# A change to a kernel

A Trainium2 kernel in Tile. Each change is traced through the code before it is run; then its result is given, and at the end why.

## The inputs

From the reference program:

~~~python
D_MODEL = 2048
BATCH = 1
SEQ = 128
DEPTH = 2
DEC_BATCH = 1
DEC_SEQ = 128
PAST_LEN = 128
GRID_W = 64
A_WIDTH = 1024
A_HEADS = 8
A_DK = A_WIDTH // A_HEADS
A_DV = A_WIDTH // A_HEADS
B_WIDTH = 1024
B_GROUPS = 4
B_CHUNK = 128
C_GROUPS = 4
SCAN_CHUNK = 64
D_FF = 5632
CONV_W = 3
N_HGRN_LAYERS = (DEPTH + 1) // 2
IN_WIDTH_0 = 5 * A_WIDTH + 2 * B_WIDTH
IN_SPLITS = (A_WIDTH, 2 * A_WIDTH, 3 * A_WIDTH, 4 * A_WIDTH, 5 * A_WIDTH, 5 * A_WIDTH + B_WIDTH)
EPS = 1e-6
kernel_name = 'hybrid_hgrn2_gmlp_fnet_convffn_diffusion_step'
_first_inputs = setup_inputs
_narrow_inputs = setup_inputs
~~~

The reference program's inputs, by name, type and shape:

~~~text
x_prompt: float32 [1, 128, 2048]
x_sample: float32 [1, 128, 2048]
state_l0_hgrn: float32 [1, 2, 8, 128, 128]
c: float32 [1, 2048]
c_ctx: float32 [2048]
mod_w_0: float32 [2048, 12288]
mod_b_0: float32 [12288]
norm1_0: float32 [2048]
w_in_0: float32 [2048, 7168]
hgrn_lb: float32 [2, 2, 1024]
hgrn_gnorm_0: float32 [128]
gmlp_vnorm_0: float32 [1024]
gmlp_ws_0: float32 [4, 128, 128]
gmlp_bs_0: float32 [4, 128]
w_out_0: float32 [2048, 2048]
norm2_0: float32 [2048]
ffn_up_0: float32 [2048, 11264]
ffn_conv_w_0: float32 [3, 11264]
ffn_conv_b_0: float32 [11264]
ffn_down_0: float32 [5632, 2048]
mod_w_1: float32 [2048, 12288]
mod_b_1: float32 [12288]
norm1_1: float32 [2048]
w_out_1: float32 [2048, 2048]
norm2_1: float32 [2048]
ffn_up_1: float32 [2048, 11264]
ffn_conv_w_1: float32 [3, 11264]
ffn_conv_b_1: float32 [11264]
ffn_down_1: float32 [5632, 2048]
final_norm: float32 [2048]
~~~

## The kernel

This version passes the check below. Parts that the changes do not touch are left out, as marked.

~~~python
from collections import deque
from contextlib import ExitStack
import numpy as np
import concourse.bass as bass
import concourse.tile as tile
from concourse import mybir
from concourse._compat import with_exitstack
F32 = mybir.dt.float32
F32R = mybir.dt.float32r
U8 = mybir.dt.uint8
AF = mybir.ActivationFunctionType
ALU = mybir.AluOpType
PSUM = bass.MemoryType.PSUM
P = 128
D = 2048
KD = D // P
T = 256
# ... lines 18 to 34 stand in the diff
SLOT_B = (0, 1, 2, 3, 12, 13, 14, 15)
SLOT_A = (4, 5, 6, 7, 8, 9, 10, 11)
class Stream:
    def __init__(self, nc, raw_pool, hl_pool):
        self.nc, self.hl_pool = nc, hl_pool
        self.pools = {"raw": raw_pool}
        self.order = {"raw": [], "early": []}
        self.steps = []
        self.units = []
        self.bg = deque()
        self.tails = deque()
        self.soon = deque()
        self.flags = set()
    def unit(self, ap, steps, pool="raw"):
        u = len(self.units)
        self.units.append([ap, len(steps), None, pool, len(self.order[pool])])
        self.order[pool].append(u)
        for s in steps:
            s["u"] = u
            self.steps.append(s)
    def call(self, fn):
        self.steps.append(dict(kind="call", fn=fn))
    def run(self):
        nc = self.nc
        todo = [s for s in self.steps if s["kind"] == "main"]
        state = dict(split=0, dma=0)
        def loads():
            while state["dma"] < len(self.units):
                u = self.units[state["dma"]]
                before = u[4] - RAW_BUFS
# ... lines 65 to 71 stand in the diff
            loads()
        def split_next():
            s = todo[state["split"]]
            if s["u"] >= state["dma"]:
                return False
            raw = self.units[s["u"]][2]
# ... lines 78 to 89 left out
        done = 0
        loads()
        for s in self.steps:
            if s["kind"] == "call":
                s["fn"]()
            elif s["kind"] == "ahead":
                while state["split"] < done + s["n"] and split_next():
                    pass
            elif s["kind"] == "raw":
                loaded(s)
                s["fn"](self.units[s["u"]][2])
# ... lines 101 to 109 stand in the diff
                while "w" not in s:
                    if not split_next():
                        self.soon.popleft()()
                if s["pre"]:
                    s["pre"]()
                s["fn"](*s.pop("w"))
# ... lines 116 to 131 left out
    def hurry(self):
        while self.soon:
            self.soon.popleft()()
# ... lines 135 to 141 left out
def backbone_kernel(ctx: ExitStack, tc: tile.TileContext, a: dict):
    nc = tc.nc
    const = ctx.enter_context(tc.tile_pool(name="const", bufs=1))
    raw_pool = ctx.enter_context(tc.tile_pool(name="raw", bufs=RAW_BUFS))
    hl_pool = ctx.enter_context(tc.tile_pool(name="hl", bufs=HL_BUFS))
# ... lines 147 to 153 stand in the diff
        return acc_pool.tile([P, 512], F32, tag="acc", name="acc")
    X = const.tile([P, KD, T], F32, name="X")
    H = const.tile([P, KD, 512], F32R, name="H")
    held = {}
    late = {}
# ... lines 159 to 173 stand in the diff
    st = Stream(nc, raw_pool, hl_pool)
    def open_g0():
        held["G0"] = const.tile([P, 16, 512], F32R, tag="g0", name="G0")
    def g0(i):
        return held["G0"][:, i]
# ... lines 179 to 211 stand in the diff
        nc.scalar.activation(out=lbt, in_=lbt, func=AF.Exp)
        nc.vector.tensor_add(out=top, in0=lbt[:, 0], in1=lbt[:, 1])
        nc.vector.reciprocal(out=top, in_=top)
        nc.vector.tensor_mul(out=lb[:, 0], in0=lbt[:, 0], in1=top)
# ... lines 216 to 264 stand in the diff
        if mod_todo:
            _, ap, step = mod_todo.popleft()
            st.unit(ap, [step])
# ... lines 268 to 276 left out
    def add_square(t):
        if t == 0:
            stat["late"] = []
        if t >= 12:
            sq = late["pool"].tile([P, T], F32, tag="sq4", name="sq4", bufs=4)
# ... lines 282 to 284 left out
        sq = tmp.tile([P, T], F32, tag="sq", name="sq")
# ... lines 286 to 315 left out
    def sum_tokens(x, first, last):
        if first:
            stat["ps"] = misc()
        for g in range(2):
            nc.tensor.matmul(
                stat["ps"][:, g : g + 1],
                lhsT=x[:, g * P : (g + 1) * P],
                rhs=ones[:, 0:1],
                start=(first and g == 0),
# ... lines 325 to 335 stand in the diff
            ps = misc()
            across(ps, d)
            nc.scalar.copy(out=rstd, in_=ps[:, 0:T])
        return rows
    def set_amul(gain, sec, k0=0, n=KD):
        nc.vector.scalar_tensor_tensor(
            out=amul[:, :, k0 : k0 + n],
            in0=mods[:, sec, :, k0 : k0 + n],
            scalar=1.0,
            in1=vec(gain + k0, n).unsqueeze(1).to_broadcast([P, 2, n]),
            op0=ALU.add,
            op1=ALU.mult,
        )
    def put_norm(gain, sec=None, ahead=HL_BUFS):
        rows = []
        def sums():
            st.flush()
            if sec is not None:
                set_amul(gain, sec)
            parts = [ssum] + stat["late"]
# ... lines 356 to 366 stand in the diff
        n = src.shape[-1]
        nc.scalar.copy(out=out[:, 0:n], in_=src)
        nc.vector.tensor_tensor(
            out=out[:, n : 2 * n], in0=src, in1=out[:, 0:n].bitcast(F32), op=ALU.subtract
        )
    def make_h(kt, shift):
        h = tmp.tile([P, T], F32, tag="h", name="h")
        (nc.vector if kt < 2 else nc.gpsimd).tensor_tensor(
            out=h, in0=X[:, kt], in1=rstd, op=ALU.mult
        )
        for g in range(2):
            s = slice(g * P, (g + 1) * P)
            nc.vector.tensor_scalar(
                out=h[:, s],
                in0=h[:, s],
                scalar1=amul[:, g, kt : kt + 1],
                scalar2=mods[:, shift, g, kt : kt + 1],
                op0=ALU.mult,
                op1=ALU.add,
            )
        split(H[:, kt], h)
# ... lines 388 to 395 left out
    def t_products(ps, wh, wl, rhs, kts, first, last):
        for j in range(4):
            b, jj = divmod(j, 2)
            c = slice(j * P, (j + 1) * P)
            for i, kt in enumerate(kts):
                for n, (w, xs) in enumerate(((wh, HI), (wh, LO), (wl, HI))):
                    nc.tensor.matmul(
# ... lines 403 to 407 left out
                        skip_group_check=True,
                    )
    def n_products(ps, wh, wl, rhs, kts, first, last):
        for g in range(2):
            hi, lo = slice(g * P, (g + 1) * P), slice(T + g * P, T + (g + 1) * P)
            for i, kt in enumerate(kts):
                for n, (xs, w) in enumerate(((hi, wh), (hi, wl), (lo, wh))):
                    nc.tensor.matmul(
                        ps[g][:, :],
                        lhsT=rhs(kt)[:, xs],
                        rhs=w[:, i, :],
                        start=(kt == first and n == 0),
                        stop=(kt == last and n == 2),
# ... lines 421 to 427 stand in the diff
                    ps.clear()
                    ps.extend(acc() for _ in range(2))
                products(ps, wh, wl, rhs, kts, first, last)
                if kts[1] == last:
                    end(ps)
            steps.append(
                dict(kind="main", half=half, fn=fn, pre=(lambda kts=kts: pre(kts)) if pre else None)
            )
        st.unit(ap, steps)
    def put_group(weight, index, nk, products, rhs, end, pre=None, after=None):
        ps = []
# ... lines 439 to 443 left out
    def hk(kt):
        return H[:, kt]
    def put_mixers():
        cur = {}
        class sp:
            @staticmethod
            def tile(*args, **kw):
                return held["mixers"].tile(*args, **{"bufs": 1, **kw})
        def begin():
# ... lines 453 to 458 stand in the diff
            "p (b w d h t) -> p b w d h t", b=2, w=2, d=2, h=2
        )
        def store(out, ps, spill, func, queue=st.bg, front=False):
            for b in range(2):
                o = out[:, b * 512 : (b + 1) * 512]
                if spill is not None:
                    nc.vector.tensor_tensor(out=o, in0=ps[b], in1=spill[:, b], op=ALU.add)
                else:
                    nc.scalar.activation(out=o, in_=ps[b], func=func or AF.Copy)
            if spill is not None and func is not None:
                todo = (lambda: nc.scalar.activation(out=out, in_=out, func=func), None)
                if front:
                    queue.extendleft(reversed(todo))
                else:
                    queue.extend(todo)
        def end_z(pair):
            def end(ps, spill=None):
# ... lines 476 to 501 left out
            def end(ps, spill=None):
                if block:
                    st.until(("uses", name))
                t = cur[name] = sp.tile([P, 4, T], F32, tag=name, name=name)
                cur[name + " block"] = block
                store(t.rearrange("p j t -> p (j t)"), ps, spill, func, st.bg if name == "q" else st.tails, name == "ga")
            return end
        def end_v(block):
            def end(ps, spill=None):
                if block:
                    st.until(("uses", "v"))
                v = cur["v"] = sp.tile([P, 2, 512], F32, tag="v", name="v")
                store(v.rearrange("p g n -> p (g n)"), ps, spill, None)
                queue_pair(2 * block)
# ... lines 516 to 523 left out
        def queue_head(pair, hh, pt):
# ... lines 525 to 529 left out
            scale = float(P) ** -0.5
# ... lines 531 to 536 left out
            def part(g, d):
                return slice((2 * g + d) * P, (2 * g + d + 1) * P)
            def scan():
                s0 = alloc("s0", [P, 2, P])
                nc.scalar.dma_start(out=s0, in_=a["s0"][h])
                B = alloc("B", [P, 2, T])
                for d in range(2):
# ... lines 544 to 550 stand in the diff
                        op1=ALU.add,
                    )
            def diffs():
                Dt, E = alloc("D", [P, 2, T]), alloc("E", [P, 2, T])
                for d in range(2):
                    b = chunks(t["B"][:, d])
                    ref, end = (31, 32)[d], (63, 0)[d]
# ... lines 558 to 574 left out
            def scaled():
                nc.gpsimd.tensor_tensor(out=t["D"], in0=K, in1=t["D"], op=ALU.mult)
                nc.gpsimd.tensor_tensor(out=t["E"], in0=K, in1=t["E"], op=ALU.mult)
                for d in range(2):
                    nc.vector.scalar_tensor_tensor(
                        out=Z[:, d], in0=q, scalar=scale, in1=Z[:, d], op0=ALU.mult, op1=ALU.mult
                    )
                for d in range(2):
                    nc.vector.scalar_tensor_tensor(
                        out=K[:, d], in0=q, scalar=scale, in1=t["B"][:, d], op0=ALU.mult, op1=ALU.mult
# ... lines 585 to 591 stand in the diff
                        nc.tensor.transpose(kt[:, part(g, d)], t["E"][:, d, s], ident)
                        for ch in range(2):
                            o0 = 64 * ch
                            e, l = (0, 32) if d == 0 else (32, 0)
                            for j0, jn, i0 in ((0, 64, l), (e, 32, e)):
                                j0, i0 = o0 + j0, o0 + i0
                                nc.tensor.matmul(
                                    ps[j0 : j0 + jn, part(g, d).start + i0 : part(g, d).start + i0 + 32],
                                    lhsT=t["D"][:, d, g * P + j0 : g * P + j0 + jn],
                                    rhs=Z[:, d, g * P + i0 : g * P + i0 + 32],
                                    start=True,
# ... lines 603 to 609 stand in the diff
                S1 = alloc("S1", [P, 4, P])
                S2 = alloc("S2", [P, 2, P])
                for g in range(2):
# ... lines 613 to 620 left out
                for d in range(2):
                    end = (63, 0)[d]
                    first, second = 64 * d + end, 64 * (1 - d) + end
# ... lines 624 to 665 left out
                t["sq"] = tmp.tile([P, T], F32, tag="sq", name="osq")
# ... lines 667 to 708 left out
        def end_vb(block):
            def end(ps, spill=None):
# ... lines 711 to 716 left out
                def stats(g):
                    vv = vvs[g]
                    vs = sp.tile([P, 2], F32, tag="vs", name="vs", bufs=2)
                    for i in range(2):
                        sq = tmp.tile([P, T], F32, tag="h", name="vsq")
# ... lines 722 to 729 left out
                def mix(i):
                    m = misc()
                    gi = 2 * block + i
                    for ct in range(2):
                        for g in range(2):
                            c0 = i * T + ct * P
                            o0 = ct * T + g * P
# ... lines 737 to 743 stand in the diff
                    for ct in range(2):
                        j = 2 * i + ct
                        b8 = 4 * block + j
                        y = tmp.tile([P, T], F32, tag="h", name="y")
                        for g in range(2):
                            nc.vector.scalar_tensor_tensor(
# ... lines 750 to 756 stand in the diff
                        nc.gpsimd.tensor_tensor(out=y, in0=y, in1=u4[:, j], op=ALU.mult)
                        split(g0(SLOT_B[b8]), y)
                for f, i in ((stats, 0), (stats, 1), (mix, 0), (mix, 1)):
                    st.tails.extend((lambda f=f, i=i: f(i), None))
                st.flag(("uses", "u"), st.tails)
            return end
# ... lines 763 to 770 left out
        spill = const.tile([P, N_SPILL, 2, 512], F32, tag="g0", name="spill")
        pss = [[] for _ in range(N_SPILL)]
        def to_spill(i, first):
            def end(ps):
                for b in range(2):
                    if first:
                        nc.scalar.copy(out=spill[:, i, b], in_=ps[b])
                    else:
                        nc.vector.tensor_tensor(
# ... lines 780 to 818 stand in the diff
                for j in range(4):
                    t = 4 * cg + j
                    for g in range(2):
                        s = slice(g * P, (g + 1) * P)
                        z = ps[j // 2][:, (j % 2) * T + g * P : (j % 2) * T + (g + 1) * P]
                        nc.vector.scalar_tensor_tensor(
                            out=X[:, t, s],
                            in0=z,
                            scalar=mods[:, sec, g, t : t + 1],
                            in1=X[:, t, s],
                            op0=ALU.mult,
                            op1=ALU.add,
                        )
                    if square:
                        add_square(t)
            put_group(
# ... lines 835 to 839 left out
                end,
                None,
                after if cg == 0 else None,
# ... lines 843 to 857 stand in the diff
                    c[:, P:T].rearrange("p (r t) -> p r t", r=2),
                    z[:, P:T].rearrange("p (r t) -> p r t", r=2),
                    64,
# ... lines 861 to 872 stand in the diff
            return c
        base_up = 0
# ... lines 875 to 881 stand in the diff
                    zs, cv = [], {}
                    for b in range(2):
                        z = late["pool"].tile([P, 2, T], F32, tag="z", name="z", bufs=3)
                        nc.scalar.copy(out=z.rearrange("p j t -> p (j t)"), in_=ps[b])
                        zs += [z[:, 0], z[:, 1]]
                    def task(j):
                        cv[j] = conv(zs[j], tile0 + 2 * gi + j % 2 + (NFT if j >= 2 else 0))
                    def gate(j):
# ... lines 890 to 896 stand in the diff
                    a["up"][layer],
                    base_up,
                    KD,
# ... lines 900 to 932 stand in the diff
            ab = late["pool"].tile([P, 512], F32, tag="z", name="ab", bufs=3)
            a3 = late["pool"].tile([P, P], F32, tag="a3", name="a3")
            nc.scalar.copy(out=ab[:, 0:256], in_=ps[:, 0:256])
            nc.gpsimd.memset(ab[:, 256:257], 0.0)
            nc.scalar.copy(out=ab[:, 257:512], in_=ps[:, 257:512])
# ... lines 938 to 940 left out
        def stage2(n, ab, a3):
            cg, g = divmod(n, 2)
            y = misc()
            for i, (l, r, sgn) in enumerate(
                (
                    (ab[:, 0:128], ab[:, 256:384], 1),
                    (ab[:, 128:256], ab[:, 384:512], 1),
                    (a3, ab[:, 256:384], 2),
                    (ab[:, 128:256], ab[:, 384:512], 2),
# ... lines 950 to 957 stand in the diff
            nc.vector.tensor_tensor(
                out=held["G0"][:, 4 * cg : 4 * cg + 4, T + g * P : T + (g + 1) * P],
                in0=yv,
                in1=out_h.bitcast(F32),
                op=ALU.subtract,
            )
        def fn():
            st.flush()
            prev = None
            for kt in range(4):
                make_h(kt, 6)
            for n in range(9):
                now = stage1(n) if n < 8 else None
                for kt in range(2 * n + 4, min(KD, 2 * n + 6)):
                    make_h(kt, 6)
                if prev:
                    stage2(n - 1, *prev)
                prev = now
        st.call(fn)
    def finish():
        for kt in range(KD):
            if kt % 3 < 2:
                nc.vector.scalar_tensor_tensor(
                    out=X[:, kt], in0=X[:, kt], scalar=vec(C_FIN + kt), in1=rstd, op0=ALU.mult, op1=ALU.mult
                )
            else:
                nc.scalar.mul(X[:, kt], X[:, kt], vec(C_FIN + kt))
                nc.gpsimd.tensor_tensor(out=X[:, kt], in0=X[:, kt], in1=rstd, op=ALU.mult)
            if kt % 2 == 1:
                eng = nc.sync if kt % 4 == 1 else nc.scalar
                eng.dma_start(out=a["out_y"][:, kt - 1 : kt + 1], in_=X[:, kt - 1 : kt + 1])
# ... lines 989 to 1009 stand in the diff
    def reload_x():
        st.flush()
        phase.close()
        open_late()
        nc.scalar.dma_start(out=X, in_=a["x"])
    put_projection(a["w_out"][0], KD, g0, 2, True, after=reload_x)
# ... lines 1016 to 1028 left out
    put_norm(None, ahead=0)
    st.call(finish)
    st.run()
def _host(inputs):
# ... lines 1033 to 1035 left out
    def units(w, order):
        k, n = w.shape[0], len(order)
        w = w[:, order].reshape(k // 512, 4, P, n // 512, 512)
        return np.ascontiguousarray(w.transpose(3, 0, 2, 1, 4)).reshape(-1, P, 2048)
    a = {}
    cst = []
    for l in range(2):
# ... lines 1043 to 1051 stand in the diff
    a["cond"] = np.stack([per_channel(x["c_ctx"]), per_channel(x["c"][0])], 1)
    a["cst"] = np.concatenate(cst, 1)
    assert a["cst"].shape == (P, N_CST)
    a["x"] = np.concatenate(
        [x[n][0].reshape(P, KD, P).transpose(2, 1, 0) for n in ("x_prompt", "x_sample")], 2
    )
    a["s0"] = x["state_l0_hgrn"][0].transpose(1, 2, 0, 3)
    a["wsT"] = x["gmlp_ws_0"].transpose(2, 0, 1)
    a["bs"] = np.broadcast_to(x["gmlp_bs_0"][None], (P, 4, P))
    plain = np.arange(D)
    mod = []
# ... lines 1063 to 1069 stand in the diff
    A = 1024
    order = []
    for b in range(2):
# ... lines 1073 to 1081 left out
    rows = np.empty(D, np.int64)
# ... lines 1083 to 1091 left out
    ups, downs = [], []
    for l in range(2):
        order = []
        for i in range(NFT // 2):
# ... lines 1096 to 1103 stand in the diff
    same = (j // 64) == (i // 64)
    fwd, bwd = same & (j <= i), same & (j >= i)
    a["cmask"] = np.concatenate([fwd, bwd, fwd, bwd], 1).astype(np.float32)
    ang = 2 * np.pi * ((j * i) % P) / P
    a["pos"] = (np.stack([np.cos(ang), -np.sin(ang), np.sin(ang)], 1) / 256).astype(np.float32)
# ... lines 1109 to 1124 left out
    for name, shape in _OUTS.items():
# ... lines 1126 to 1133 left out
~~~

## The check

Each version is built for the chip and then run in the instruction-level simulator with its race detector on. The run must end, and the outputs must be finite and agree with the reference within bounds. A version can fail by a data race, a semaphore race, a deadlock, NaN or inf, wrong values, a read of memory that it has not written, or a refusal by the build. The simulator fills memory that was never written with NaN and refuses most reads of bytes that still belong to an earlier tile. Tile gives a tile its slot at its first write; tiles of one tag take their slots in the order in which the code first writes them, while other ready work may be reordered; a deadlock over slots is found when the kernel is built.

## Change 1, to the kernel above

~~~diff
--- before.py
+++ after.py
@@ -18,17 +18,19 @@
 HEADS = 8
 FF = 5632
 NFT = FF // P
-HALF_TILES = (24, 20)
+CUTS = (16, 16, 12)
 EPS = 1e-6
 N_SPILL = 7
+CHUNKS = (2, 2, 4, 4, 4)
 RAW_BUFS = 4
 HL_BUFS = 3
 ACC_BUFS = 4
-MISC_BUFS = 4
+FILL = (2, 2)
+DVE_MODS = {44,45,46,47}
+MISC_BUFS = 3
 C_N1, C_N2, C_FIN = (0, 32), (16, 48), 64
 C_MODB = 80
-C_CW = C_MODB + 2 * 96
-C_LB = C_CW + 2 * 88 * 4
+C_LB = C_MODB + 2 * 96
 C_GN = C_LB + 32
 C_VN = C_GN + 1
 N_CST = C_VN + 8
@@ -65,7 +67,7 @@
                 if before >= 0 and self.units[self.order[u[3]][before]][1]:
                     break
                 u[2] = self.pools[u[3]].tile([P, 2048], F32, tag=u[3], name=u[3])
-                nc.sync.dma_start(out=u[2], in_=u[0])
+                nc.sync.dma_start(out=u[2][:, : u[0].shape[-1]], in_=u[0])
                 state["dma"] += 1
         def used(s):
             self.units[s["u"]][1] -= 1
@@ -101,9 +103,11 @@
                 used(s)
             elif s["kind"] == "pieces":
                 loaded(s)
-                pieces = s["fn"](self.units[s["u"]][2])
+                pieces, end = s["fn"](self.units[s["u"]][2])
                 self.soon.extend(pieces[:-1])
                 self.soon.append(lambda f=pieces[-1], s=s: (f(), used(s)))
+                if end:
+                    self.soon.append(end)
             else:
                 while state["split"] < min(len(todo), done + HL_BUFS) and split_next():
                     pass
@@ -147,7 +151,10 @@
     tmp = ctx.enter_context(tc.tile_pool(name="tmp", bufs=2))
     acc_pool = ctx.enter_context(tc.tile_pool(name="acc", bufs=ACC_BUFS, space=PSUM))
     misc_pool = ctx.enter_context(tc.tile_pool(name="misc", bufs=MISC_BUFS, space=PSUM))
+    mod_pool = ctx.enter_context(tc.tile_pool(name="modacc", bufs=1, space=PSUM))
     phase = ExitStack()
+    def mod_bank():
+        return mod_pool.tile([P, 512], F32, tag="modacc", name="modacc")
     def misc():
         return misc_pool.tile([P, 512], F32, tag="misc", name="misc")
     def acc():
@@ -159,15 +166,10 @@
     cst = const.tile([P, N_CST], F32, name="cst")
     mods = const.tile([P, 12, 2, KD], F32, name="mods")
     amul = const.tile([P, 2, KD], F32, name="amul")
-    cs = const.tile([P, KD, 32], F32, name="cs")
-    bsb = const.tile([P, 4, P], F32, name="bsb")
-    wsT = const.tile([P, 4, P], F32, name="wsT")
+    cs = const.tile([P, KD, 35], F32, name="cs")
+    unit = const.tile([P, 40], F32, name="unit")
     ident = const.tile([P, P], F32, name="ident")
-    pos = const.tile([P, 3, P], F32, name="pos")
     ones = const.tile([P, P], F32, name="ones")
-    cmask = const.tile([P, 512], U8, name="cmask")
-    smask = const.tile([P, T], F32, name="smask")
-    zeros = const.tile([P, P], F32R, name="zeros")
     lb = const.tile([P, 2, 2, HEADS], F32, name="lb")
     ssum = const.tile([P, T], F32, name="ssum")
     rstd = const.tile([P, T], F32, name="rstd")
@@ -179,33 +181,20 @@
     def vec(c, n=1):
         return cst[:, c : c + n]
     def setup():
-        cond = tmp.tile([P, 2, KD], F32, tag="cond", name="cond", bufs=1)
+        early = st.pools["early"]
+        cond = early.tile([P, 2, KD], F32, tag="cond", name="cond", bufs=1)
         nc.sync.dma_start(out=cond, in_=a["cond"])
-        nc.scalar.dma_start(out=cst[:, :C_CW], in_=a["cst"][:, :C_CW])
-        for i in range(2):
-            nc.scalar.dma_start(out=X[:, 8 * i : 8 * i + 8], in_=a["x"][:, 8 * i : 8 * i + 8])
-        nc.scalar.dma_start(out=ident, in_=a["ident"])
+        nc.sync.dma_start(out=cst, in_=a["cst"])
+        nc.sync.dma_start(out=ident, in_=a["ident"])
+        for i in range(4):
+            nc.sync.dma_start(out=X[:, 4 * i : 4 * i + 4], in_=a["x"][:, 4 * i : 4 * i + 4])
         nc.gpsimd.memset(cs, 0.0)
         nc.gpsimd.memset(ones, 1.0)
-        for g in range(2):
-            nc.scalar.activation(out=cs[:, :, g], in_=cond[:, g], func=AF.Silu)
-    cm = []
-    def load_mixers():
-        for t, name in ((cst[:, C_CW:], "cst"), (wsT, "wsT"), (pos, "pos"), (bsb, "bs")):
-            src = a[name][:, C_CW:] if name == "cst" else a[name]
-            nc.scalar.dma_start(out=t, in_=src)
-        cm.append(tmp.tile([P, 512], F32, tag="cm", name="cm", bufs=1))
-        nc.scalar.dma_start(out=cm[0], in_=a["cmask"])
-    def setup_mixers():
-        nc.gpsimd.tensor_copy(out=cmask, in_=cm[0])
-        nc.gpsimd.tensor_scalar(
-            out=zeros, in0=ident, scalar1=0.0, scalar2=None, op0=ALU.mult
-        )
-        nc.gpsimd.memset(smask, 1.0)
-        nc.gpsimd.memset(smask.rearrange("p (c t) -> p c t", t=64)[:, :, 0:1], 0.0)
+        nc.gpsimd.memset(unit, 0.0)
+        nc.gpsimd.memset(unit[:, 8:9], 1.0)
         raw_lb = vec(C_LB, 32).rearrange("p (d j h) -> p d j h", d=2, j=2)
-        top = tmp.tile([P, 2, HEADS], F32, tag="lbtop", name="top", bufs=1)
-        lbt = tmp.tile([P, 2, 2, HEADS], F32, tag="lbt", name="lbt", bufs=1)
+        top = early.tile([P, 2, HEADS], F32, tag="lbtop", name="top", bufs=1)
+        lbt = early.tile([P, 2, 2, HEADS], F32, tag="lbt", name="lbt", bufs=1)
         nc.vector.tensor_max(out=top, in0=raw_lb[:, :, 0], in1=raw_lb[:, :, 1])
         for j in range(2):
             nc.vector.tensor_sub(out=lbt[:, j], in0=raw_lb[:, :, j], in1=top)
@@ -216,49 +205,151 @@
         nc.vector.tensor_scalar(
             out=lb[:, 1], in0=lb[:, 0], scalar1=-1.0, scalar2=1.0, op0=ALU.mult, op1=ALU.add
         )
-    def mod_bias(s, cg):
-        b = C_MODB + 16 * s + 4 * cg
-        return vec(b, 4).unsqueeze(1).to_broadcast([P, 2, 4])
-    def mod_on_pe(s, cg):
+        for g in range(2):
+            nc.scalar.activation(out=cs[:, :, 3 + 4 * g], in_=cond[:, g], func=AF.Silu)
+        for i in range(4):
+            sq = early.tile([P, 4 * T], F32, tag="xsq", name="xsq", bufs=2)
+            x4 = X[:, 4 * i : 4 * i + 4].rearrange("p k t -> p (k t)")
+            nc.scalar.activation(out=sq, in_=x4, func=AF.Square)
+            nc.vector.tensor_add(out=sq[:, 0:512], in0=sq[:, 0:512], in1=sq[:, 512:1024])
+            if i == 0:
+                nc.vector.tensor_add(out=ssum, in0=sq[:, 0:T], in1=sq[:, T:512])
+            else:
+                for k in range(2):
+                    nc.vector.tensor_add(out=ssum, in0=ssum, in1=sq[:, k * T : (k + 1) * T])
+        sum_tokens(ssum, True, True)
+        norm_rows()()
+    mx = {}
+    def setup_mixers(pool):
+        for name, shape in (("wsT", [P, 4, P]), ("bs", [P, 4, P]), ("cmask", [P, 512])):
+            t = mx[name] = pool.tile(shape, F32, tag=name, name=name)
+            nc.sync.dma_start(out=t, in_=a[name])
+        t = mx["mask"] = pool.tile([P, 512], U8, tag="mask", name="mask")
+        nc.gpsimd.tensor_copy(out=t, in_=mx["cmask"])
+        t = mx["zeros"] = pool.tile([P, P], F32R, tag="zeros", name="zeros")
+        nc.gpsimd.tensor_scalar(out=t, in0=ident, scalar1=0.0, scalar2=None, op0=ALU.mult)
+        t = mx["starts"] = pool.tile([P, T], F32, tag="starts", name="starts")
+        nc.gpsimd.memset(t, 1.0)
+        nc.gpsimd.memset(t.rearrange("p (c t) -> p c t", t=64)[:, :, 0:1], 0.0)
+    def mod_close(ps, n, rows, store):
+        ms = tmp.tile([P, 512], F32, tag="ms", name="ms")
+        nc.scalar.copy(out=ms[:, : n * P], in_=ps[:, : n * P])
+        def close():
+            col = misc()
+            for c in range(n):
+                cc = slice(c * P, (c + 1) * P)
+                nc.tensor.transpose(col[:, cc], ms[:, cc], ident)
+            store(col[:, : n * P].rearrange("p (c j r) -> p r c j", j=4, r=32)[:, 0:rows])
+        st.soon.append(close)
+    def mod_first(kt0, n):
         ps = []
-        def unit(u):
+        width = n * P
+        per = 2048 // width
+        steps = KD // per
+        def store(col):
+            out = mods[:, 0:2, :, kt0 : kt0 + n]
+            for g in range(2):
+                nc.vector.tensor_reduce(
+                    out=out[:, :, g], in_=col[:, 4 * g : 4 * g + 2], op=ALU.add, axis=mybir.AxisListType.X
+                )
+            bias = vec(C_MODB, 32).rearrange("p (s k) -> p s k", s=2)[:, :, kt0 : kt0 + n]
+            for g in range(2):
+                nc.vector.tensor_tensor(out=out[:, :, g], in0=out[:, :, g], in1=bias, op=ALU.add)
+        def unit(s, u):
             def fn(raw):
-                if u == 0:
-                    st.hurry()
-                    ps.append(misc())
+                if s == 0 and u == 0:
+                    ps.append(mod_bank())
+                for k in range(per):
+                    j = k % 4
+                    nc.tensor.matmul(
+                        ps[0][32 * j : 32 * j + 32, :width],
+                        lhsT=cs[:, per * u + k, 3 - s : 35 - s],
+                        rhs=raw[:, width * k : width * (k + 1)],
+                        start=(s == 0 and u == 0 and k < 4),
+                        stop=(s == 1 and u == steps - 1 and k >= per - 4),
+                    )
+                if s == 1 and u == steps - 1:
+                    mod_close(ps[0], n, 8, store)
+            return fn
+        i0 = kt0 * 2
+        for s in range(2):
+            for u in range(steps):
+                yield a["mod0"][i0 + s * steps + u], [dict(kind="raw", fn=unit(s, u))]
+    def mod_section(s):
+        ps = []
+        begun = set()
+        left = [4]
+        def add(j, cols, w, x, last=False):
+            if not ps:
+                ps.append(mod_bank())
+            nc.tensor.matmul(
+                ps[0][32 * j : 32 * j + 32, cols],
+                lhsT=w,
+                rhs=x,
+                start=j not in begun,
+                stop=last,
+                skip_group_check=True,
+            )
+            begun.add(j)
+        def done():
+            left[0] -= 1
+            if not left[0]:
+                mod_close(ps[0], 4, 8, store)
+        def store(col):
+            out = mods[:, s].rearrange("p g (r c) -> p (g r) c", c=4)
+            nc.vector.tensor_reduce(out=out, in_=col, op=ALU.add, axis=mybir.AxisListType.X)
+            nc.vector.tensor_tensor(
+                out=mods[:, s],
+                in0=mods[:, s],
+                in1=vec(C_MODB + 16 * s, 16).unsqueeze(1).to_broadcast([P, 2, KD]),
+                op=ALU.add,
+            )
+        def on_pe(cg, u):
+            def fn(raw):
                 for j in range(4):
-                    nc.tensor.matmul(
-                        ps[0][32 * j : 32 * j + 32, :],
-                        lhsT=cs[:, 4 * u + j, :],
-                        rhs=raw[:, 512 * j : 512 * j + 512],
-                        start=(u == 0),
-                        stop=(u == 3),
-                    )
-                if u < 3:
-                    return
-                ms = tmp.tile([P, 512], F32, tag="ms", name="ms", bufs=1)
-                nc.scalar.copy(out=ms, in_=ps[0])
-                def close():
-                    col = misc()
-                    for c in range(4):
-                        cc = slice(c * P, (c + 1) * P)
-                        nc.tensor.transpose(col[:, cc], ms[:, cc], ident)
-                    out = mods[:, s, :, 4 * cg : 4 * cg + 4]
-                    nc.vector.tensor_reduce(
-                        out=out,
-                        in_=col.rearrange("p (c j r) -> p r c j", j=4, r=32)[:, 0:2],
-                        op=ALU.add,
-                        axis=mybir.AxisListType.X,
-                    )
-                    nc.vector.tensor_tensor(out=out, in0=out, in1=mod_bias(s, cg), op=ALU.add)
-                st.soon.append(close)
+                    w = cs[:, 4 * u + j, 3 - cg : 35 - cg]
+                    add(j, slice(0, 512), w, raw[:, 512 * j : 512 * j + 512], u == 3)
+                if u == 3:
+                    done()
             return fn
-        return [dict(kind="raw", fn=unit(u)) for u in range(4)]
+        def on_dve(cg, u, acc):
+            def piece(raw, k):
+                if not acc:
+                    acc.append(tmp.tile([P, 2, 512], F32, tag="macc", name="macc", bufs=2))
+                w = raw[:, 512 * k : 512 * k + 512]
+                for g in range(2):
+                    o, c = acc[0][:, g], cs[:, 4 * u + k, 3 + 4 * g : 4 + 4 * g]
+                    if u == 0 and k == 0:
+                        nc.vector.tensor_scalar_mul(o, w, c)
+                    else:
+                        nc.vector.scalar_tensor_tensor(
+                            out=o, in0=w, scalar=c, in1=o, op0=ALU.mult, op1=ALU.add
+                        )
+            def finish():
+                for j in range(4):
+                    g, cols = j // 2, slice(256 * (j % 2), 256 * (j % 2) + 256)
+                    r = 4 * g + cg
+                    add(j, cols, unit[:, 8 - r : 40 - r], acc[0][:, g, cols], True)
+                done()
+            def fn(raw):
+                out = [lambda k=k: piece(raw, k) for k in range(4)]
+                return out, finish if u == 3 else None
+            return fn
+        for cg in range(4):
+            acc = []
+            dve = 4 * s + cg in DVE_MODS
+            for u in range(4):
+                f = dict(kind="pieces", fn=on_dve(cg, u, acc)) if dve else dict(kind="raw", fn=on_pe(cg, u))
+                yield s, a["mod"][16 * (s - 2) + 4 * cg + u], f
+    def split_half(raw, h):
+        w = [late["pool"].tile([P, 2, 512], F32R, tag=t, name=t) for t in ("mh", "ml")]
+        r = raw[:, h * 1024 : (h + 1) * 1024].rearrange("p (k n) -> p k n", k=2)
+        nc.scalar.copy(out=w[0], in_=r)
+        nc.vector.tensor_tensor(out=w[1], in0=r, in1=w[0].bitcast(F32), op=ALU.subtract)
+        return w
     def mod_units():
         for s in range(2, 12):
-            for cg in range(4):
-                for u, step in enumerate(mod_on_pe(s, cg)):
-                    yield s, a["mod"][16 * s + 4 * cg + u], step
+            yield from mod_section(s)
     mod_todo = deque(mod_units())
     mod_rate = [0.0, 0.0]
     def put_mod():
@@ -325,11 +416,6 @@
                 stop=(last and g == 1),
                 skip_group_check=True,
             )
-    def first_square(t):
-        sq = tmp.tile([P, T], F32, tag="sq", name="sq")
-        nc.scalar.activation(out=ssum if t == 0 else sq, in_=X[:, t], func=AF.Square)
-        if t > 0:
-            nc.gpsimd.tensor_tensor(out=ssum, in0=ssum, in1=sq, op=ALU.add)
     def norm_rows():
         d = spread(rsqrt_mean(stat["ps"][:, 0:2], D, 2))
         def rows():
@@ -356,11 +442,11 @@
             for i, x in enumerate(parts):
                 sum_tokens(x, i == 0, i == len(parts) - 1)
             rows.append(norm_rows())
-        for _ in range(2):
+        for _ in range(FILL[0]):
             put_mod()
         st.steps.append(dict(kind="ahead", n=ahead))
         st.call(sums)
-        for _ in range(2):
+        for _ in range(FILL[1]):
             put_mod()
         st.call(lambda: rows[0]())
     def split(out, src):
@@ -421,7 +507,7 @@
                     )
     def put_unit(ap, kt0, first, last, products, rhs, ps, end, pre=None):
         steps = []
-        for half in range(2):
+        for half in range(ap.shape[-1] // 1024):
             kts = (kt0 + 2 * half, kt0 + 2 * half + 1)
             def fn(wh, wl, kts=kts):
                 if kts[0] == first:
@@ -453,6 +539,7 @@
             st.hurry()
             early.close()
             held["mixers"] = phase.enter_context(tc.tile_pool(name="mixers", bufs=1))
+            setup_mixers(held["mixers"])
             cur["p"] = sp.tile([P, 512], F32, tag="p", name="ptile")
             nc.gpsimd.memset(cur["p"], 0.0)
         zk = X.rearrange("p k t -> p (k t)").rearrange(
@@ -544,7 +631,7 @@
                     step = 1 if d == 0 else -1
                     nc.vector.tensor_tensor_scan(
                         out=B[:, d, ::step],
-                        data0=smask,
+                        data0=mx["starts"],
                         data1=Z[:, d, ::step],
                         initial=0.0,
                         op0=ALU.mult,
@@ -585,7 +672,7 @@
                     )
             def scores():
                 ps, kt = misc(), misc()
-                nc.tensor.matmul(ps[:, :], lhsT=zeros, rhs=H[:, 0], start=True, stop=True)
+                nc.tensor.matmul(ps[:, :], lhsT=mx["zeros"], rhs=H[:, 0], start=True, stop=True)
                 for g in range(2):
                     for d in range(2):
                         s = slice(g * P, (g + 1) * P)
@@ -603,7 +690,7 @@
                                     stop=True,
                                     skip_group_check=True,
                                 )
-                nc.vector.copy_predicated(out=cur["p"], mask=cmask, data=ps)
+                nc.vector.copy_predicated(out=cur["p"], mask=mx["mask"], data=ps)
                 nc.scalar.copy(out=alloc("KT", [P, 512]), in_=kt)
             def states():
                 u = misc(), misc()
@@ -737,7 +824,7 @@
                             nc.tensor.matmul(
                                 m[:, o0 : o0 + P],
                                 lhsT=vvs[g][:, c0 : c0 + P],
-                                rhs=wsT[:, gi, :],
+                                rhs=mx["wsT"][:, gi, :],
                                 start=True,
                                 stop=True,
                             )
@@ -750,7 +837,7 @@
                                 out=y[:, g * P : (g + 1) * P],
                                 in0=m[:, ct * T + g * P : ct * T + (g + 1) * P],
                                 scalar=vec(C_VN + b8),
-                                in1=bsb[:, gi],
+                                in1=mx["bs"][:, gi],
                                 op0=ALU.mult,
                                 op1=ALU.add,
                             )
@@ -780,39 +867,38 @@
                             out=spill[:, i, b], in0=ps[b], in1=spill[:, i, b], op=ALU.add
                         )
             return end
-        for s in range(4):
-            waiting = deque(first_mods(s + 1)) if s < 3 else deque()
-            if s == 3:
+        kt0 = 0
+        for s, n in enumerate(CHUNKS):
+            final = s == len(CHUNKS) - 1
+            waiting = deque() if final else deque(mod_first(kt0 + n, CHUNKS[s + 1]))
+            every = -(-len(waiting) // (N_SPILL - 2))
+            if final:
                 st.call(begin)
             for i in range(N_SPILL):
                 products, end = order[i]
-                done = to_spill(i, s == 0) if s < 3 else lambda ps, i=i, end=end: end(ps, spill[:, i])
-                put_unit(
-                    a["w_in"][4 * i + s], 4 * s, 4 * s, 4 * s + 3, products, hk, pss[i], done
+                done = (
+                    (lambda ps, i=i, end=end: end(ps, spill[:, i])) if final else to_spill(i, s == 0)
                 )
-                if s == 2 and i == 0:
-                    st.call(load_mixers)
-                if s == 3 and i == 0:
-                    st.call(setup_mixers)
-                for _ in range(2 if i in (1, 2, 3) else 1):
+                ap = a["w_in"][4 * i + kt0 // 4]
+                if n == 2:
+                    ap = ap[:, 512 * (kt0 % 4) : 512 * (kt0 % 4) + 1024]
+                put_unit(ap, kt0, kt0, kt0 + n - 1, products, hk, pss[i], done)
+                for _ in range(every):
                     if waiting:
                         st.unit(*waiting.popleft(), pool="early")
                         if not waiting:
-                            st.call(lambda s=s: st.soon.extend(stage_h(s + 1)))
-                if s == 3:
+                            st.call(lambda k=kt0 + n, m=CHUNKS[s + 1]: st.soon.extend(stage_h(k, m)))
+                if final:
                     share_mods()
             assert not waiting
+            kt0 += n
         st.call(open_g0)
         for i in range(N_SPILL, len(order)):
             products, end = order[i]
             put_group(a["w_in"], 4 * i, KD, products, hk, end)
-    def first_mods(cg):
-        for s in range(2):
-            for u, step in enumerate(mod_on_pe(s, cg)):
-                yield a["mod"][16 * s + 4 * cg + u], [step]
-    def stage_h(s):
-        out = [lambda: set_amul(C_N1[0], 1, 4 * s, 4)]
-        return out + [lambda kt=kt: make_h(kt, 0) for kt in range(4 * s, 4 * s + 4)]
+    def stage_h(kt0, n):
+        out = [lambda: set_amul(C_N1[0], 1, kt0, n)]
+        return out + [lambda kt=kt: make_h(kt, 0) for kt in range(kt0, kt0 + n)]
     def put_projection(weight, nk, rhs, sec, square, base=0, after=None):
         for cg in range(4):
             def end(ps, cg=cg):
@@ -843,15 +929,18 @@
             )
     def open_late():
         late["pool"] = ctx.enter_context(tc.tile_pool(name="late", bufs=2))
-        late["G1"] = late["pool"].tile([P, 8, 512], F32R, name="G1", bufs=1)
+        late["cw"] = late["pool"].tile([P, 2 * 88 * 4], F32, name="cw", bufs=1)
+        nc.sync.dma_start(out=late["cw"], in_=a["cw"])
+        late["pos"] = late["pool"].tile([P, 3, P], F32, name="pos", bufs=1)
+        nc.sync.dma_start(out=late["pos"], in_=a["pos"])
     def put_ffn(layer):
-        def gk(i):
-            return g0(i) if i < 16 else late["G1"][:, i - 16]
-        cw0 = C_CW + layer * 88 * 4
+        cw0 = layer * 88 * 4
+        def tap(c):
+            return late["cw"][:, c : c + 1]
         def conv(z, ft):
             c = late["pool"].tile([P, T], F32, tag="c", name="c", bufs=5)
             w = cw0 + 4 * ft
-            nc.scalar.activation(out=c, in_=z, func=AF.Identity, scale=vec(w + 1), bias=vec(w + 3))
+            nc.scalar.activation(out=c, in_=z, func=AF.Identity, scale=tap(w + 1), bias=tap(w + 3))
             views = [
                 (c[:, 0:P], z[:, 0:P], P),
                 (
@@ -861,12 +950,12 @@
                 ),
             ]
             for co, zi, n in views:
-                for tap, o, i in ((0, slice(1, n), slice(0, n - 1)), (2, slice(0, n - 1), slice(1, n))):
+                for i, to, of in ((0, slice(1, n), slice(0, n - 1)), (2, slice(0, n - 1), slice(1, n))):
                     nc.vector.scalar_tensor_tensor(
-                        out=co[..., o],
-                        in0=zi[..., i],
-                        scalar=vec(w + tap),
-                        in1=co[..., o],
+                        out=co[..., to],
+                        in0=zi[..., of],
+                        scalar=tap(w + i),
+                        in1=co[..., to],
                         op0=ALU.mult,
                         op1=ALU.add,
                     )
@@ -875,7 +964,7 @@
         base_down = 0
         tile0 = 0
         pre = pre_h(6 * layer + 3)
-        for half, nt in enumerate(HALF_TILES):
+        for part, nt in enumerate(CUTS):
             for gi in range(nt // 2):
                 def end(ps, gi=gi, tile0=tile0):
                     st.flush()
@@ -890,7 +979,7 @@
                         sg = late["pool"].tile([P, T], F32, tag="sg", name="sg", bufs=2)
                         nc.scalar.activation(out=sg, in_=cv[j], func=AF.Silu)
                         nc.gpsimd.tensor_tensor(out=sg, in0=sg, in1=cv[j + 2], op=ALU.mult)
-                        split(gk(2 * gi + j), sg)
+                        split(g0(2 * gi + j), sg)
                     for f, j in ((task, 0), (task, 2), (gate, 0), (task, 1), (task, 3), (gate, 1)):
                         st.bg.extend((lambda f=f, j=j: f(j), None))
                 put_group(
@@ -900,33 +989,28 @@
                     t_products,
                     hk,
                     end,
-                    pre if half == 0 and gi == 0 else None,
+                    pre if part == 0 and gi == 0 else None,
                 )
                 base_up += 4
             put_mods_through(6 * layer + 5)
-            put_projection(a["down"][layer], nt, gk, 6 * layer + 5, half == 1, base_down)
+            put_projection(a["down"][layer], nt, g0, 6 * layer + 5, part == 2, base_down)
             base_down += nt
             tile0 += nt
     def put_fourier():
+        d = []
         def dft(raw):
-            raw = raw.rearrange("p (k n) -> p k n", k=4)
-            d = late["G1"]
-            nc.scalar.copy(out=d[:, 4:8], in_=raw)
-            nc.vector.tensor_tensor(
-                out=d[:, 0:4], in0=raw, in1=d[:, 4:8].bitcast(F32), op=ALU.subtract
-            )
+            d.extend(split_half(raw, h) for h in range(2))
         st.unit(a["dft"], [dict(kind="raw", fn=dft)])
         def stage1(n):
             cg, g = divmod(n, 2)
             ps = acc()
             hi, lo = slice(g * P, (g + 1) * P), slice(T + g * P, T + (g + 1) * P)
-            d = late["G1"]
             for k in range(4):
-                for m, (xs, w) in enumerate(((hi, 4), (lo, 4), (hi, 0))):
+                for m, (xs, w) in enumerate(((hi, 0), (lo, 0), (hi, 1))):
                     nc.tensor.matmul(
                         ps[:, :],
                         lhsT=H[:, 4 * cg + k, xs],
-                        rhs=d[:, w + k],
+                        rhs=d[k // 2][w][:, k % 2],
                         start=(k == 0 and m == 0),
                         stop=(k == 3 and m == 2),
                     )
@@ -950,8 +1034,8 @@
                 )
             ):
                 c = slice(i * P, (i + 1) * P)
-                nc.tensor.matmul(y[:, c], lhsT=l, rhs=pos[:, 0], start=True, stop=False)
-                nc.tensor.matmul(y[:, c], lhsT=r, rhs=pos[:, sgn], start=False, stop=True)
+                nc.tensor.matmul(y[:, c], lhsT=l, rhs=late["pos"][:, 0], start=True, stop=False)
+                nc.tensor.matmul(y[:, c], lhsT=r, rhs=late["pos"][:, sgn], start=False, stop=True)
             yv = y.rearrange("p (i n) -> p i n", i=4)
             out_h = held["G0"][:, 4 * cg : 4 * cg + 4, g * P : (g + 1) * P]
             nc.scalar.copy(out=out_h, in_=yv)
@@ -989,21 +1073,9 @@
     early = ExitStack()
     st.pools["early"] = early.enter_context(tc.tile_pool(name="early", bufs=RAW_BUFS))
     setup()
-    for t in range(KD):
-        first_square(t)
-    first = {}
-    def first_h():
-        first["rows"]()
-        st.soon.extend(stage_h(0))
-        st.hurry()
-    for n, (ap, steps) in enumerate(first_mods(0)):
+    for n, (ap, steps) in enumerate(mod_first(0, CHUNKS[0])):
         st.unit(ap, steps, pool=("raw", "early")[n % 2])
-        if n == 5:
-            st.call(lambda: sum_tokens(ssum, True, True))
-        if n == 6:
-            st.call(lambda: first.update(rows=norm_rows()))
-    st.steps.append(dict(kind="ahead", n=2))
-    st.call(first_h)
+    st.call(lambda: (st.soon.extend(stage_h(0, CHUNKS[0])), st.hurry()))
     mod_rate[0] = 1.0
     put_mixers()
     put_mods_through(2)
@@ -1043,9 +1115,11 @@
         cst += [per_channel(x[f"norm1_{l}"]), per_channel(x[f"norm2_{l}"])]
     cst.append(per_channel(x["final_norm"]))
     cst += [per_channel(x[f"mod_b_{l}"]) for l in range(2)]
+    cw = []
     for l in range(2):
         taps = np.concatenate([x[f"ffn_conv_w_{l}"], x[f"ffn_conv_b_{l}"][None]], 0)
-        cst.append(taps.reshape(4, 2 * NFT, P).transpose(2, 1, 0).reshape(P, -1))
+        cw.append(taps.reshape(4, 2 * NFT, P).transpose(2, 1, 0).reshape(P, -1))
+    a["cw"] = np.concatenate(cw, 1)
     cst.append(x["hgrn_lb"].reshape(2, 2, HEADS, P).transpose(3, 0, 1, 2).reshape(P, 32))
     cst.append(x["hgrn_gnorm_0"].reshape(P, 1))
     cst.append(per_channel(x["gmlp_vnorm_0"]))
@@ -1063,7 +1137,14 @@
     for l in range(2):
         w = x[f"mod_w_{l}"]
         mod += [units(w[:, D * i : D * (i + 1)], plain) for i in range(6)]
-    a["mod"] = np.concatenate(mod, 0)
+    a["mod"] = np.concatenate(mod[2:], 0)
+    mod, c0 = [], 0
+    for n in CHUNKS:
+        for i in range(2):
+            w = x["mod_w_0"][:, D * i + c0 : D * i + c0 + n * P].reshape(-1, 16 // n, P, n * P)
+            mod.append(w.transpose(0, 2, 1, 3).reshape(-1, P, 2048))
+        c0 += n * P
+    a["mod0"] = np.concatenate(mod, 0)
     head = np.arange(P)
     def cols(base, tiles):
         return np.concatenate([base + P * t + head for t in tiles])
@@ -1096,8 +1177,8 @@
             order += [cols(0, (2 * i, 2 * i + 1)), cols(FF, (2 * i, 2 * i + 1))]
         ups.append(units(x[f"ffn_up_{l}"], np.concatenate(order)))
         w = x[f"ffn_down_{l}"]
-        cut = HALF_TILES[0] * P
-        downs.append(np.concatenate([units(w[:cut], plain), units(w[cut:], plain)]))
+        cuts = np.cumsum(CUTS[:-1]) * P
+        downs.append(np.concatenate([units(v, plain) for v in np.split(w, cuts)]))
     a["up"], a["down"] = np.stack(ups), np.stack(downs)
     a["ident"] = np.eye(P, dtype=np.float32)
     j, i = np.arange(P)[:, None], np.arange(P)[None, :]
~~~

### Trace

1. The hunks in order.
   - Constants: `CUTS`, `CHUNKS`, `FILL`, `DVE_MODS = {44,45,46,47}`, `MISC_BUFS` 4 to 3; `C_CW` leaves `cst`.
   - Stream: the load DMA takes the source width; "pieces" steps return `(pieces, end)`.
   - Pools: new PSUM pool `modacc`, bufs 1. `cs` becomes [P,16,35]; new `unit` [P,40]; six constants are removed.
   - `setup`: tiles come from `early`, `ssum` from squares. `setup_mixers` fills `mx`.
   - Modulation: `mod_close`, `mod_first`, `mod_section` (PE or DVE path), `split_half`.
   - `put_norm`, `put_unit`: fill counts and half counts.
   - Mixers: reads through `mx[...]`; chunk loop over `CHUNKS`; `stage_h(kt0, n)`.
   - Late phase: `cw`, `pos` in `late`; `G1` removed; FFN in three parts; DFT weights in `mh`/`ml`.
   - Host: `cw`, `mod[2:]`, `mod0`, cuts.

2. PSUM space. acc 4 + misc 3 + modacc 1 = 8 banks, and the Trainium skill's PSUM page gives 8 per partition. It fits exactly.

3. Load widths. With n=2 the slice `ap[:, 512 * (kt0 % 4) : ... + 1024]` is 0:1024 for kt0=0 and 1024:2048 for kt0=2. `put_unit` makes 1024//1024 = 1 half with kts (0,1) or (2,3). The raw tile's upper half is unwritten; the printed step count asks for half 0 only. For kt0=4, 8, 12 there are two halves and w_in index 4i+1, 4i+2, 4i+3. The chunk sum is 16. The lines that split raw halves are left out; nothing printed reads past half 0.

4. First-modulation indices. `i0 = kt0 * 2` gives 0, 4, 8, 16, 24; unit counts are 4, 4, 8, 8, 8, and the host appends 2, 2 or 4 units per section in the same order. `every` is 1 for 4 units and 2 for 8, with 7 mixer units per chunk, so `assert not waiting` holds.

5. Row placement in `mod_first`. The Silu writes columns 3 and 7 of `cs`, the memset covers the rest. With `lhsT=cs[..., 3 - s : 35 - s]`, group g lands at row 4g+s; `store` reads `col[:, 4 * g : 4 * g + 2]`, rows 4g and 4g+1. For n=2, k runs 0..7 with j=k%4: start falls on the first trip's k=0..3, one per quadrant. Later writes accumulate across s=1. Each quadrant writes all `:width` columns, and `mod_close` copies exactly `: n * P`. Every byte copied was written.

6. Can the single modacc slot deadlock between users? A `mod_first` bank is copied out by `nc.scalar.copy` directly inside the last raw step, before the next `mod_bank()`. Section units on PE likewise run to `left[0] == 0` in order before the next section's first add. A DVE finish delayed in `st.soon` could leave its section open, but the set names only section 11, the last. Section 10 has then been copied when its fourth `done()` ran. No cycle.

7. Section on the PE path, s=2, cg=0, u=0. For j=0..3, `add(j, slice(0, 512), ...)` writes 32 partitions by 512 columns with `start=j not in begun`. All four quadrants and all 512 columns are written; cg=1..3 accumulate into rows 4g+cg, zeros elsewhere. `mod_close(ps[0], 4, 8, store)` then copies [128, 512]. Complete for sections 2 to 10.

8. Section 11. `dve = 4 * s + cg in DVE_MODS`: 44, 45, 46, 47 for cg=0..3, so all four are DVE and no `on_pe` exists in this section. Is the bank still fully written? `finish` loops j=0..3 with `cols = slice(256 * (j % 2), 256 * (j % 2) + 256)`:
   - j=0: partitions 0-31, columns 0-255.
   - j=1: partitions 32-63, columns 256-511.
   - j=2: partitions 64-95, columns 0-255.
   - j=3: partitions 96-127, columns 256-511.

   For cg=1, 2, 3 the same four rectangles are hit again with start False. `unit[:, 8 - r : 40 - r]` puts the sum in row r (r=7 gives 1:33, in range), so the written part is right. Partitions 0-31 columns 256-511, 32-63 columns 0-255, and their counterparts above are never written under section 11's tile.

9. Who reads them? The fourth `finish` calls `done()`, `left[0]` reaches 0, and `ms[:, : n * P], in_=ps[:, : n * P]` with n=4 copies all 128 partitions by 512 columns. Half of those bytes lack a write by this tile. The bank's slot last held section 10's tile (modacc has one buffer), so the bytes still belong to that tile. The start flag does not help: the skill's PSUM page says `first_mm` clears bits, not data, so old data remains. The reduction in `store` over j would also add section 10's leftovers.

10. Is section 11 reached? `mod_todo` holds s=2..11 and `put_mods_through(6 * layer + 5)` with layer 1 asks for section 11. Its queued pieces must run for `mods[:, 11]`, which the last down projection reads as `scalar=mods[:, sec, g, ...]`. The parts of `put_mods_through` left out do not change which columns `finish` writes.

11. DVE accumulation itself: at u=0, k=0 `tensor_scalar_mul` writes both g halves of `macc`, later pieces add. `acc` is per cg, two buffers. All are SBUF operands starting at partition 0, legal for VectorE.

12. Moved reads. `mx["wsT"]`, `"bs"`, `"mask"`, `"zeros"`, `"starts"` are written in `setup_mixers` inside `begin`, which is a call placed before the final chunk's units and hence before scans, scores and mixes. `mx["mask"]` is converted from the loaded `cmask`. `late["cw"]` and `late["pos"]` are loaded in `open_late`, before the FFN and Fourier. `G1` has no printed reader left; the parts use at most 16 slots of G0. `split_half` allocates `mh`, `ml` twice against bufs 2. These close.

13. Early setup: `ssum` is formed from four 4-tile blocks; i=0 adds sq 0:T and T:512, later both k. `norm_rows()()` follows `sum_tokens`. The total of SBUF cannot be formed from what is printed, since several tiles are left out.

14. Weighing: the access in step 9 depends on no schedule; every order leaves half the bank unwritten by section 11's tile when the full copy runs. No earlier certain fault was met. The forecast is a refused read of bytes that belong to an earlier tile; wrong values would be the result only if that read were let through.

Verdict before the run: it reads memory that it has not written, or goes out of bounds (chance of passing: 4 in 100).

### Result

The version read memory that it had not written, or went out of bounds.

~~~text
RuntimeError: Attempt to read data for psum tensor modacc_16666 (id: 271) accessed memory that's potentially conflicting with
  - modacc_14448 (line 157, id: 235)
~~~

## Trying a fix

Step 9 found it, on the rectangles of step 8: modacc_16666 (id 271) is section 11's bank, and modacc_14448 (line 157, id 235) is the bank's earlier tile. A Vector memset at the first finish supplies the missing bytes and keeps DVE_MODS.

~~~diff
--- before.py
+++ after.py
@@ -327,4 +327,7 @@
                         )
             def finish():
+                if not ps:
+                    ps.append(mod_bank())
+                    nc.vector.memset(ps[0][:, :], 0.0)
                 for j in range(4):
                     g, cols = j // 2, slice(256 * (j % 2), 256 * (j % 2) + 256)
~~~

The memset writes all 128 by 512 elements before the first add; start=True clears bits and keeps data, so the unused rectangles stay zero and the sums stay right. No tile or slot is added, and Tile orders the memset before the matmuls. The remaining risk is a fault hidden behind this one, such as a delayed close of section 11 passing a read of mods, which rests on left-out lines. Chance of passing: 87 in 100.

The patched version passed the check.

The run confirms that a section whose first writer is `finish` now passes; the patched version was not run on a chip. The patch cures the fault: the unused rectangles hold zeros, which add nothing in `store`, and `DVE_MODS` stays whole. It costs one full-bank VectorE write, where half the bank would do. The message names tiles, not sections: that modacc_16666 is section 11's rests on the code. No other printed place needs mending.

## Why change 1 failed

The deciding rule, that most reads of bytes which still belong to an earlier tile are refused, is the simulator's, as The check states. Before the change `mod_on_pe` protected these lines: each of its four quadrants was written over all 512 columns before `nc.scalar.copy(out=ms, in_=ps[0])` read the bank.

On a chip the values would be wrong (not run): the Trainium skill's PSUM page says `first_mm` clears bits, not data, so `store`, which sums over j, adds the earlier section's partial sums to `mods[:, 11]`.

The trace in hindsight. Steps 8 and 9 decided it and hold: the four rectangles per cg, set against the full-width copy. Recounted: 4 × 32 × 256 of 128 × 512 elements written, half; rows r = 0 to 7; unit counts 4, 4, 8, 8, 8; starts 0, 4, 8, 16, 24; `every` 1 or 2; all agree. Steps 3 and 10 rested partly on left-out lines (the splitting of raw halves, the body of `put_mods_through`); the pass of the patched version met no fault there. The build finished, so the SBUF total left open in step 13 fits and the slot deadlock asked about in step 6 was not found.

To carry over. When a tile can be filled by more than one path, check each mix of paths that can occur, also the one in which every group takes the path that fills only a part: list the partition and column rectangles that this tile's own writes cover and compare them with the range that is read from it.
